# A change to a kernel

A Trainium2 kernel in raw Bass. Each change is traced through the code before it is run; then its result is given, and at the end why.

## The inputs

From the reference program:

~~~python
D_MODEL = 1024
BATCH = 1
SEQ = 512
DEPTH = 1
N_META = 16
ATT_HEADS = 8
ATT_HEAD_DIM = D_MODEL // 16
ATT_WIDTH = ATT_HEADS * ATT_HEAD_DIM
KV_LATENT = D_MODEL // 8
IDX_HEADS = 4
IDX_DIM = D_MODEL // 16
TOPK_MAX = 256
Q_BLOCK = 128
ML_HEADS = 4
ML_V_DIM = D_MODEL // 8
ML_QK_DIM = ML_V_DIM // 2
ML_WIDTH = ML_HEADS * ML_V_DIM
ML_CHUNK = 64
CONV_WIDTH = 4
GATE_SOFTCAP = 15.0
M_INIT = -1e30
D_FF = ((8 * D_MODEL // 3 + 255) // 256) * 256
LN_EPS = 1e-5
IN_SIZES = (ATT_WIDTH, KV_LATENT, IDX_HEADS * IDX_DIM, IDX_DIM, IDX_HEADS,
            2 * ML_HEADS * ML_QK_DIM, ML_WIDTH, ML_WIDTH, ML_HEADS, ML_HEADS)
D_IN = sum(IN_SIZES)
kernel_name = "hymba_dsa_mlstm_macaron_deepnorm"
_drawn_inputs = setup_inputs
def setup_inputs(seed: int = 0) -> dict:
    key = jax.random.key(seed)
    ks = jax.random.split(key, 24)
    beta = (8 * DEPTH) ** -0.25
    f32 = jnp.float32
    def nrm(k, shape, scale):
        return jax.random.normal(k, shape, f32) * scale
    return {
        "x": nrm(ks[0], (BATCH, SEQ, D_MODEL), 1.0),
        "meta_tokens": nrm(ks[1], (N_META, D_MODEL), 1.0),
        "ln1_g": 1.0 + nrm(ks[2], (DEPTH, D_MODEL), 0.02),
        "ln1_b": nrm(ks[3], (DEPTH, D_MODEL), 0.02),
        "ffn1_w_gate": nrm(ks[4], (DEPTH, D_MODEL, D_FF), D_MODEL ** -0.5),
        "ffn1_w_up": nrm(ks[5], (DEPTH, D_MODEL, D_FF), D_MODEL ** -0.5),
        "ffn1_w_down": nrm(ks[6], (DEPTH, D_FF, D_MODEL), D_FF ** -0.5 * beta),
        "w_in": nrm(ks[7], (DEPTH, D_MODEL, D_IN), D_MODEL ** -0.5),
        "w_uk": nrm(ks[8], (DEPTH, ATT_HEADS, ATT_HEAD_DIM, KV_LATENT), ATT_HEAD_DIM ** -0.5),
        "w_uv": nrm(ks[9], (DEPTH, ATT_HEADS, KV_LATENT, ATT_HEAD_DIM), KV_LATENT ** -0.5),
        "kv_norm_g": 1.0 + nrm(ks[10], (DEPTH, KV_LATENT), 0.02),
        "conv_w": nrm(ks[11], (DEPTH, CONV_WIDTH, 2 * ML_HEADS * ML_QK_DIM), CONV_WIDTH ** -0.5),
        "b_igate": nrm(ks[12], (DEPTH, ML_HEADS), 0.1),
        "b_fgate": jnp.linspace(3.0, 6.0, ML_HEADS, dtype=f32)[None, :] + nrm(ks[13], (DEPTH, ML_HEADS), 0.1),
        "ml_norm_g": 1.0 + nrm(ks[14], (DEPTH, ML_WIDTH), 0.02),
        "w_out": nrm(ks[15], (DEPTH, D_MODEL, D_MODEL), D_MODEL ** -0.5 * beta),
        "ln2_g": 1.0 + nrm(ks[16], (DEPTH, D_MODEL), 0.02),
        "ln2_b": nrm(ks[17], (DEPTH, D_MODEL), 0.02),
        "ffn2_w_gate": nrm(ks[18], (DEPTH, D_MODEL, D_FF), D_MODEL ** -0.5),
        "ffn2_w_up": nrm(ks[19], (DEPTH, D_MODEL, D_FF), D_MODEL ** -0.5),
        "ffn2_w_down": nrm(ks[20], (DEPTH, D_FF, D_MODEL), D_FF ** -0.5 * beta),
        "ln3_g": 1.0 + nrm(ks[21], (DEPTH, D_MODEL), 0.02),
        "ln3_b": nrm(ks[22], (DEPTH, D_MODEL), 0.02),
    }
def setup_inputs(seed=0):
    import zlib
    import numpy as np
    out = dict(_drawn_inputs(seed))
    spreads = {}
    factors = {'kv_norm_g': 8.0,
     'b_igate': 64.0,
     'ml_norm_g': 44.838,
     'ln2_g': 2.832,
     'ln2_b': 2.835,
     'ln3_g': 7.568,
     'ln3_b': 7.78}
    for name, (base, spread) in spreads.items():
        noise = np.random.default_rng([zlib.crc32(name.encode()), seed]).standard_normal(out[name].shape)
        drawn = base * np.exp(spread * noise) if base else spread * noise
        out[name] = __import__('jax').numpy.asarray(drawn.astype(out[name].dtype))
    for name, factor in factors.items():
        out[name] = (out[name] * factor).astype(out[name].dtype)
    return out
~~~

## The kernel

This version passes the check below. Parts that the changes do not touch are left out, as marked.

~~~python
from contextlib import ExitStack
import numpy as np
import concourse.bass as bass
from concourse import mybir
F32 = mybir.dt.float32
F32R = mybir.dt.float32r
ALU = mybir.AluOpType
ACT = mybir.ActivationFunctionType
AX = mybir.AxisListType
P = 128
D = 1024
KT = D // P
N_META = 16
SEQ = 512
T = N_META + SEQ
# ... lines 16 to 29 left out
START = [0] + [N_META + P * j for j in range(4)]
ROWS = [N_META] + [P] * 4
NT = len(START)
END = [s + r for s, r in zip(START, ROWS)]
# ... lines 34 to 36 left out
UW = 2048
HALF_W = UW // 2
HALF_FT = FT // 2
DOWN_W = HALF_FT * P
FFN_UNITS = FT + 2 * KT
MIX_UNITS = 14
UNIT0 = {0: 0, 2: FFN_UNITS + MIX_UNITS}
MIX0 = FFN_UNITS
N_PROJ = 10
LATE_UNITS = {1: 12, 3: 13, 5: 14}
GROUPS = 2 * (NT - 1)
VW = ML_DV + 2
V_G = [0, 16]
V_B = [8, 24]
# ... lines 51 to 56 stand in the diff
def build(nc, a, out):
    ctx = ExitStack()
    with ctx:
        def sb(name, shape, dt=F32, scope=ctx):
            return scope.enter_context(nc.sbuf_tensor(name, shape, dt))
        def sem(name):
            return ctx.enter_context(nc.semaphore(name))
        ps = ctx.enter_context(nc.psum_tensor("ps", [P, 8, 512], F32))
# ... lines 65 to 67 left out
        wraw = sb("wraw", [P, 2, UW])
        whi = sb("whi", [P, 2, UW], F32R)
        wlo = sb("wlo", [P, 2, UW], F32R)
        sil = sb("sil", [P, 2, T])
# ... lines 72 to 76 left out
        zsum, ssum = ht[:, 0, :], ht[:, 1, :]
        def cols(v, p):
            return halves(v) if p == 0 else v[:, N_META:T]
        def flat(v, p):
            return v if p == 0 else v[:, N_META:T]
        def bank(b, p):
            return pair(b) if p == 0 else ps[:, b, :]
# ... lines 84 to 87 left out
        def halves(v):
            return v.rearrange("p (b n) -> p b n", b=2)
        split_scope = ExitStack()
        xh = sb("xh", [P, KT, T], F32R, split_scope)
        xl = sb("xl", [P, KT, T], F32R, split_scope)
# ... lines 93 to 97 left out
        with ExitStack() as s:
# ... lines 99 to 102 left out
            cs = sb("cs", [P, NT, 256], F32, s)
# ... lines 104 to 131 left out
        bst3 = sil[:, 0, 0:4 * KT * 6].rearrange("p (j n) -> p j n", j=4)
        mv3 = sil[:, 0, 192:200].rearrange("p (j n) -> p j n", j=4)
        sd3, rstd3 = sil[:, 0, 200:204], sil[:, 0, 204:208]
        SC_OFF = [None] + [sum(END[1:j]) for j in range(1, NT)]
# ... lines 136 to 148 left out
        kw = sil[:, :, :].rearrange("p e t -> p (e t)")[:, 0:1024].rearrange("p (i f) -> p i f", i=4)
        e_arg, k_arg = sil[0:4, 0, :], sil[0:4, 1, :]
# ... lines 151 to 161 left out
        cmat = cs[:, :, 0:LAT]
# ... lines 163 to 176 left out
        w_lo = sem("w_lo")
        w_used = sem("w_used")
        F = []
        for p in range(3):
            names = ["gate_done", "silu_done", "mul_done", "hh_done", "hl_done"] if p != 1 else []
            names += ["z_done"]
            if p != 2:
                names += ["sq_done", "sums_done", "zsum_done", "stats_done", "mu2_done", "var_done", "varc_done",
                          "sd_done", "rstd_done", "sub_done", "norm_done", "hi_done", "aff_done", "split_done"]
            F.append({n: sem(f"{n}{p}") for n in names})
        half_done = sem("half_done")
        proj_evac = sem("proj_evac")
# ... lines 189 to 271 left out
        def filled(eng, use):
            if use % 2 == 0:
                eng.wait_ge(half_done, use // 2 + 1)
            else:
                eng.wait_ge(w_used, MIX0 + use // 2 + 1)
        def keys(r, n, b):
            return ps[0:r, b, 0:n] if n <= 512 else ps[0:r, b:b + 2, 0:n // 2]
        def like_keys(v, n):
            return v if n <= 512 else halves(v)
        def kview(w):
            return w[0].rearrange("(k p) n -> p k n", p=P)
        def slot3(t, s, n):
            return t[:, s, 0:(UW // n if n != P else UW // P) * n].rearrange("p (k n) -> p k n", n=n)
        @block.sync
        def _(sp):
# ... lines 287 to 292 left out
            def slot_free(u, first):
                if not first:
                    sp.wait_ge(w_lo, u - 1)
            def load_gate_up(p, s, f, u, first=False):
                slot_free(u, first)
                g, v = kview(a[f"ffn{p // 2 + 1}_w_gate"]), kview(a[f"ffn{p // 2 + 1}_w_up"])
                dst = wraw[:, s, :].rearrange("p (m k n) -> p m k n", m=2, n=P)
                if first and s == 0:
                    load_inputs(0)
                    sp.dma_start(dst[:, 0], g[:, :, bass.ts(f, P)]).then_inc(gate0_in, 16)
                    for k0 in (0, 4):
                        sp.dma_start(dst[:, 1, k0:k0 + 4], v[:, k0:k0 + 4, bass.ts(f, P)]).then_inc(raw_in[s], 16)
                    return
                sp.dma_start(dst[:, 0], g[:, :, bass.ts(f, P)]).then_inc(raw_in[s], 16)
                sp.dma_start(dst[:, 1], v[:, :, bass.ts(f, P)]).then_inc(raw_in[s], 16)
            def load_down(p, half, m, u):
                slot_free(u, False)
                w = kview(a[f"ffn{p // 2 + 1}_w_down"])
                dst = wraw[:, half, 0:DOWN_W].rearrange("p (k n) -> p k n", n=P)
# ... lines 312 to 314 left out
            def ffn(p):
                u0 = UNIT0[p]
# ... lines 317 to 322 left out
                with sp.Fori(1, FT // 2) as i:
                    for s in range(2):
                        load_gate_up(p, s, 2 * i + s, 2 * i + (u0 + s))
                for half in range(2):
                    load_down(p, half, 0, u0 + FT + half)
                if p == 2:
                    sp.wait_ge(w_used, u0 + FT)
                    sp.dma_start(gb[:, 0, :], a["ln3_g"].broadcast_to([P, D])).then_inc(gb_in, 16)
                    sp.dma_start(gb[:, 1, :], a["ln3_b"].broadcast_to([P, D])).then_inc(gb_in, 16)
                with sp.Fori(1, KT) as m:
                    for half in range(2):
                        load_down(p, half, m, 2 * m + (u0 + FT + half))
            def mixer():
                for n in range(MIX_UNITS):
                    u = MIX0 + n
                    s = u % 2
                    slot_free(u, False)
                    dst = slot3(wraw, s, 256)
                    if n == 1:
                        sp.dma_start(dst[:, :, 0:LAT], w_in[:, :, C_CKV:C_CKV + LAT]).then_inc(raw_in[s], 16)
                        sp.dma_start(dst[:, :, LAT:S_IF], w_in[:, :, C_KI:C_KI + S_IF - LAT]).then_inc(raw_in[s], 16)
                        sp.dma_start(dst[:, :, S_IF:256], w_in[:, :, C_IF:C_IF + 8]).then_inc(raw_in[s], 16)
# ... lines 345 to 347 left out
                    if n < N_PROJ:
                        c0 = {0: C_QI, 2: C_QA, 3: C_QA + 256, 4: C_QK, 5: C_QK + 256, 6: C_V, 7: C_V + 256,
                              8: C_O, 9: C_O + 256}[n]
                        src = w_in[:, :, c0:c0 + 256]
                    else:
                        src = w_out[:, :, (n - N_PROJ) * 256:(n - N_PROJ + 1) * 256]
                    for k0 in (0, 4):
                        sp.dma_start(dst[:, k0:k0 + 4, :], src[:, k0:k0 + 4, :]).then_inc(raw_in[s], 16)
            def load_mixer_params():
                sp.wait_ge(w_used, FFN_UNITS)
# ... lines 358 to 381 left out
        def _(pool):
# ... lines 383 to 392 left out
            def x_lo(k, hi_sem, n, done, p):
                pool.wait_ge(hi_sem, n)
                pool.tensor_tensor(flat(xl[:, k, :], p), flat(x[:, k, :], p), flat(xh[:, k, :], p).bitcast(F32), ALU.subtract)\
                    .then_inc(done, 1)
            def sums(p):
                s = F[p]
# ... lines 399 to 404 left out
                pool.memset(zsum, 0.0).then_inc(s["sums_done"], 1)
                pool.memset(ssum, 0.0).then_inc(s["sums_done"], 1)
                pool.wait_ge(s["sums_done"], 2)
                zs, ss = flat(zsum, p), flat(ssum, p)
                def add(m, sq_slot, n):
                    pool.wait_ge(s["z_done"], n)
                    pool.tensor_tensor(zs, zs, flat(x[:, m, :], p), ALU.add).then_inc(s["zsum_done"], 1)
                    pool.wait_ge(s["sq_done"], n)
                    pool.tensor_tensor(ss, ss, flat(sil[:, sq_slot, :], p), ALU.add).then_inc(s["sums_done"], 1)
# ... lines 414 to 423 left out
            def norm_lo(p):
                for k in range(KT):
                    x_lo(k, F[p]["aff_done"], k + 1, F[p]["split_done"], p)
            def mix_lo(n):
                u = MIX0 + n
                pool.wait_ge(w_hi, u + 1)
                pool.tensor_tensor(wlo[:, u % 2, :], wraw[:, u % 2, :], whi[:, u % 2, :].bitcast(F32), ALU.subtract)\
                    .then_inc(w_lo, 1)
            def mixer():
                pool.wait_ge(w_used, FFN_UNITS)
# ... lines 434 to 449 left out
                pool.wait_ge(w_lo, MIX0 + 2)
                mix_lo(2)
                mix_lo(3)
                for j in range(1, NT):
                    pool.wait_ge(acc_done, 4 * j)
                    d = sc[:, SC_OFF[j] + START[j]:SC_OFF[j] + END[j]]
                    pool.affine_select(out=d, in_=d, compare_op=ALU.is_ge, fill=-MASKED if j == 1 else MASKED, base=0,
                                       pattern=[[-1, P]], channel_multiplier=1).then_inc(idx_masked, 1)
                def causal_mask(j):
                    pool.wait_ge(bias_ready, j)
                    d = sc[:, SC_OFF[j] + START[j]:SC_OFF[j] + END[j]]
# ... lines 461 to 481 left out
                for h in range(ML_H):
                    pool.wait_ge(yml_hi, h + 1)
                    pool.tensor_tensor(xl[:, 4 + h, N_META:T], yml(h), xh[:, 4 + h, N_META:T].bitcast(F32),
                                       ALU.subtract)\
# ... lines 486 to 494 left out
            for i, q in enumerate(POOL_HALVES):
# ... lines 496 to 500 left out
        def _(act):
# ... lines 502 to 506 left out
            def hi(u, s, width, late, first=False):
                act.wait_ge(raw_in[s], landed(u, s, late))
                if not first:
                    act.wait_ge(w_used, u - 1)
                act.activation(whi[:, s, 0:width], wraw[:, s, 0:width], ACT.Copy).then_inc(w_hi, 1)
            def input_hi():
                for k in range(KT):
                    if k == 1:
                        act.wait_ge(gate0_in, 16)
                        act.activation(whi[:, 0, 0:HALF_W], wraw[:, 0, 0:HALF_W], ACT.Copy).then_inc(gate0_hi, 1)
                    if k == KT // 2:
                        act.wait_ge(raw_in[0], 32)
                        act.activation(whi[:, 0, HALF_W:UW], wraw[:, 0, HALF_W:UW], ACT.Copy).then_inc(w_hi, 1)
                    if k == KT - 2:
                        hi(1, 1, UW, False, first=True)
                    act.wait_ge(x_copied, k + 1)
                    act.activation(xh[:, k, :], x[:, k, :], ACT.Copy).then_inc(xin_hi, 1)
            def ffn(p):
                s, u0, late = F[p], UNIT0[p], p > 0
                def hidden(f, e, first):
                    act.wait_ge(s["gate_done"], f + 1)
                    if not first:
                        act.wait_ge(s["mul_done"], f - 1)
                    act.activation(cols(sil[:, e, :], p), bank(4 * e, p), ACT.Silu).then_inc(s["silu_done"], 1)
                    act.wait_ge(s["mul_done"], f + 1)
                    act.activation(flat(hh[:, f, :], p), flat(ht[:, e, :], p), ACT.Copy).then_inc(s["hh_done"], 1)
                hidden(0, 0, True)
                hi(u0 + 2, 0, UW, late)
                hidden(1, 1, True)
                with act.Fori(1, FT // 2 - 1) as i:
                    for e in range(2):
                        hi(2 * i + (u0 + 1 + e), 1 - e, UW, late)
                        hidden(2 * i + e, e, False)
                hi(u0 + FT - 1, 1, UW, late)
                hidden(FT - 2, 0, False)
                hi(u0 + FT, 0, DOWN_W, late)
                hidden(FT - 1, 1, False)
                hi(u0 + FT + 1, 1, DOWN_W, late)
                hi(u0 + FT + 2, 0, DOWN_W, late)
                with act.Fori(0, KT // 2 - 1) as i:
                    for e in range(2):
# ... lines 548 to 550 left out
                        hi(2 * m + (u0 + FT + 3), 1, DOWN_W, late)
                        hi(2 * m + (u0 + FT + 4), 0, DOWN_W, late)
# ... lines 553 to 556 left out
                hi(u0 + FT + 15, 1, DOWN_W, late)
                if p == 0:
                    hi(MIX0, 0, UW, late)
                    square(p, KT - 1, 1)
                    hi(MIX0 + 1, 1, UW, True)
# ... lines 562 to 564 left out
            def copy_rows(m, e):
                act.wait_ge(z_turned, m + 1)
                act.activation(zrow[:, :, bass.ts(m, P)], ps[:, 4 + e, :].rearrange("p (j c) -> p j c", j=4), ACT.Copy)\
                    .then_inc(z_copied, 1)
            def square(p, m, e):
                s = F[p]
                act.wait_ge(s["z_done"], m + 1)
                act.wait_ge(s["sums_done"], m + 1)
                act.activation(flat(sil[:, e, :], p), flat(x[:, m, :], p), ACT.Square).then_inc(s["sq_done"], 1)
# ... lines 574 to 580 stand in the diff
                    act.wait_ge(s["norm_done"], k + 1)
                    if k == 0:
                        act.wait_ge(vec_ready, 1)
                    g, b = vec[:, V_G[p] + k:V_G[p] + k + 1], vec[:, V_B[p] + k:V_B[p] + k + 1]
                    xk = flat(x[:, k, :], p)
                    act.activation(flat(xh[:, k, :], p), xk, ACT.Identity, bias=b, scale=g).then_inc(s["hi_done"], 1)
                    act.activation(xk, xk, ACT.Identity, bias=b, scale=g).then_inc(s["aff_done"], 1)
            def proj_out(n, src, dst, func=ACT.Copy):
                filled(act, n)
                act.activation(dst, src, func).then_inc(proj_evac, 1)
            def mixer():
                for c in range(2):
                    proj_out(c, ps[:, 2 * c, :], qi[:, c, N_META:T])
# ... lines 594 to 602 stand in the diff
                for c in range(2):
                    act.wait_ge(ki_turned, c + 1)
                    r = slice(64 * c, 64 * c + 64)
                    act.activation(kit[r, 0:END[3]], ps[r, 4 + 2 * c, 0:END[3]], ACT.Copy)
                    act.activation(kit[r, END[3]:T], ps[r, 5 + 2 * c, 0:P], ACT.Copy).then_inc(ki_ready, 1)
                proj_out(4, ps[:, 0, :], qa[:, 0, N_META:T])
                for k in range(4 * (NT - 1)):
# ... lines 610 to 613 left out
                    src = keys(ROWS[j], END[j], 4 + 2 * (k % 2))
                    dst = like_keys(sil[0:ROWS[j], k % 2, 0:END[j]], END[j])
                    act.activation(dst, src, ACT.Relu).then_inc(relu_done, 1)
# ... lines 617 to 622 left out
                act.activation(ct[:, 0:END[3]], ps[:, 4, 0:END[3]], ACT.Copy)
                act.activation(ct[:, END[3]:T], ps[:, 5, 0:P], ACT.Copy).then_inc(ct_ready, 1)
                hi(MIX0 + 4, 0, UW, False)
                for c in range(2):
                    proj_out(6 + c, ps[:, 2 * c, :], qa[:, 2 + c, N_META:T])
                hi(MIX0 + 5, 1, UW, True)
                act.wait_ge(pad_ready, 1)
                def qk_out(n):
                    for c in range(2):
                        proj_out(2 * n + c, pair(2 * c), halves(up[:, 2 * (n - 4) + c, CONV - 1:CONV - 1 + T]))
                    hi(MIX0 + n + 2, n % 2, UW, True)
                def v_out(n, part):
# ... lines 635 to 638 left out
                    else:
                        proj_out(2 * n + 1, ps[:, 2, 0:256].rearrange("p (h v) -> p h v", h=2),
                                 v1[:, 4, h0:h0 + 2, 0:ML_DV])
                        hi(MIX0 + n + 2, n % 2, UW, True)
# ... lines 643 to 650 left out
                def copy_num(j):
                    for c, b in ((0, 4), (1, 7)):
                        act.wait_ge(num_done, 2 * (j - 1) + c + 1)
                        act.activation(nums[:, c::2, j - 1, :], ps[:, b, 0:2 * VW].rearrange("p (h v) -> p h v", h=2),
                                       ACT.Copy).then_inc(num_copied, 1)
# ... lines 656 to 658 left out
                act.activation(tok[:, :, 0:4], tt[:, :, 0:4], ACT.Copy)
# ... lines 660 to 677 left out
                hi(MIX0 + 10, 0, UW, True)
# ... lines 679 to 683 left out
                hi(MIX0 + 11, 1, UW, True)
                copy_num(4)
                for h in range(ATT_H):
# ... lines 687 to 690 left out
                    act.activation(ql[:, h, N_META:T], ps[:, 4 + h % 4, :], ACT.Copy).then_inc(ql_ready, 1)
                attention()
                for m in range(KT):
                    square(1, m, m % 2)
                    if m in LATE_UNITS:
                        hi(MIX0 + LATE_UNITS[m], LATE_UNITS[m] % 2, UW, True)
                hi(UNIT0[2] + 1, 1, UW, True)
            def mlstm_hi(h):
                act.wait_ge(yml_ready, h + 1)
                act.activation(xh[:, 4 + h, N_META:T], yml(h), ACT.Copy).then_inc(yml_hi, 1)
            def attention():
                def exps(G, qs):
                    j, g = 1 + G // 2, G % 2
                    n = END[j]
                    for q in qs:
# ... lines 706 to 712 left out
                        act.activation(pbuf[G % 2][:, q, 0:n], sil[:, k % 2, 0:n], ACT.Exp,
                                       bias=nmax[:, j, h:h + 1], scale=ATT_SCALE,
                                       accum_out=rsum[:, j, h:h + 1]).then_inc(p_ready, 1)
                def copy_odd(G, tiles):
                    for i in tiles:
                        t = TP0[G] + i
                        if t % 2 == 1:
# ... lines 720 to 722 left out
                            act.activation(pt_flat[0:ROWS[i], 512:1024], ps[0:ROWS[i], 1, :], ACT.Copy)\
                                .then_inc(pt_odd, 1)
                late = None
                for G in range(GROUPS + 1):
# ... lines 727 to 735 left out
                    if G >= 1:
# ... lines 737 to 741 left out
                        act.activation(olt[g], ps[:, 3, :], ACT.Copy).then_inc(ol_ready, 1)
# ... lines 743 to 748 left out
            def att_hi(j):
                act.wait_ge(yt_turned, j)
                act.activation(xh[:, 0:4, START[j]:END[j]], ps[:, 2, :].rearrange("p (c r) -> p c r", c=4),
                               ACT.Copy).then_inc(ya_hi, 1)
# ... lines 753 to 760 left out
            for i, q in enumerate(POOL_HALVES):
                act.wait_ge(centred, q + 1)
                act.activation(half_row(zrow, q), half_row(zrow, q), ACT.Copy, scale=rstd3[:, q // 2:q // 2 + 1])\
                    .then_inc(scaled, 1)
        @block.tensor
        def _(pe):
            def split_product(s, col, k, b, first, last, data, p=0, passes=(0, 1, 2)):
                w_h, w_l = whi[:, s, col:col + P], wlo[:, s, col:col + P]
                a_h, a_l = data
                for n, (w, v) in enumerate(((w_h, a_h), (w_l, a_h), (w_h, a_l))):
                    if n in passes:
                        for e, width, mov in moving(v[:, k, :], p):
                            mm = pe.matmul(ps[:, b + e, 0:width], w, mov, start=(first and n == 0), stop=(last and n == 2))
                return mm
            X = (xh, xl)
            def turn(k):
# ... lines 777 to 779 left out
                if k % 4 == 0:
                    pe.wait_ge(rows_in[k // 4], 16 * 2)
                for j in range(NT):
                    dst = ps[:, b, START[j]:END[j]] if j < 4 else ps[:, b + 1, 0:P]
                    tp = pe.transpose(dst, xin[0:ROWS[j], j, k * P:(k + 1) * P], ident[0:ROWS[j], 0:ROWS[j]])
                tp.then_inc(x_turned, 1)
# ... lines 786 to 799 stand in the diff
                    for k in range(4):
                        turn(k)
                    pe.wait_ge(gate0_lo, 1)
                    first_unit(range(4), (0,))
                    pe.wait_ge(w_lo, 1)
                    first_unit((0, 1), (1,))
                    turn(4)
                    first_unit((2,), (1,))
                    turn(5)
                    first_unit((3,), (1,))
                    turn(6)
                    first_unit((4,), (0, 1))
                    turn(7)
                    first_unit((5, 6, 7), (0, 1))
# ... lines 814 to 820 stand in the diff
                        pe.wait_ge(s["mul_done"], f - 1)
                    for m in range(2):
# ... lines 823 to 829 stand in the diff
                def down(m, b, u):
                    for half in range(2):
                        pe.wait_ge(w_lo, u + (half + 1))
                        for k in range(HALF_FT):
                            kk = half * HALF_FT + k
                            if isinstance(m, int) and m == 0 and kk == FT - 1:
                                pe.wait_ge(s["hl_done"], FT)
                            mm = split_product(half, k * P, kk, b, kk == 0, kk == FT - 1, (hh, hl), p)
                        mm.then_inc(w_used, 1)
                        if p == 2 and half == 0 and not (isinstance(m, int) and m == 0):
                            turn_z(m - 1, 5 - b // 2, m)
                def turn_z(m, b, n):
                    pe.wait_ge(s["z_done"], n)
                    if not (isinstance(m, int) and m == 0):
                        pe.wait_ge(z_copied, m)
                    for j in range(4):
                        mm = pe.transpose(ps[:, b, j * P:(j + 1) * P], ht[:, b - 4, START[j + 1]:END[j + 1]], ident[:, :])
# ... lines 847 to 849 left out
                for m in range(2):
                    down(m, 2 * m, u0 + FT + 2 * m)
# ... lines 852 to 854 left out
                with pe.Fori(1, KT // 2) as i:
                    for e in range(2):
                        pe.wait_ge(s["z_done"], 2 * i + (e - 1))
                        down(2 * i + e, 2 * e, 4 * i + (u0 + FT + 2 * e))
                if p == 2:
                    turn_z(KT - 1, 5, KT)
            def keep_warm(n):
                for _ in range(n):
                    pe.matmul(ps[:, 0, 0:P], mean_w[:, :], mean_w[:, :], start=True, stop=True)
            def stats(p):
                s = F[p]
# ... lines 866 to 875 stand in the diff
                    mm.then_inc(s["stats_done"], 1)
            def by_feature(n, use, mc, p=0):
                u = MIX0 + n
                for k in range(KT):
                    mm = split_product(u % 2, k * 256 + mc * P, k, 2 * (use % 2), k == 0, k == KT - 1, X, p)
                mm.then_inc(w_used if use % 2 else half_done, 1)
            def by_token(dst, j, w_h, w_l):
                for k in range(KT):
                    t0 = START[j]
                    v_h, v_l = xh[:, k, t0:t0 + P], xl[:, k, t0:t0 + P]
                    for n, (v, w) in enumerate(((v_h, w_h(k)), (v_l, w_h(k)), (v_h, w_l(k)))):
                        mm = pe.matmul(dst, v, w, start=(k == 0 and n == 0), stop=(k == KT - 1 and n == 2))
                return mm
            def bank_pair_free(use):
                if use >= 2:
                    pe.wait_ge(proj_evac, use - 1)
            def unit(n, p=0):
                pe.wait_ge(w_lo, MIX0 + n + 1)
                for c in range(2):
                    bank_pair_free(2 * n + c)
                    by_feature(n, 2 * n + c, c, p)
            def unit_v(n):
                u = MIX0 + n
                s = u % 2
                pe.wait_ge(w_lo, u + 1)
                for j in range(NT):
                    if j in (0, 4):
                        bank_pair_free(2 * n + j // 4)
                    mm = by_token(ps[:, j // 2, (j % 2) * 256:(j % 2) * 256 + 256], j,
                                  lambda k: whi[:, s, k * 256:(k + 1) * 256], lambda k: wlo[:, s, k * 256:(k + 1) * 256])
# ... lines 906 to 921 stand in the diff
                for k in range(4):
                    q_a0(k)
                pe.wait_ge(proj_evac, 4)
                for c in range(2):
                    for j in range(NT):
                        b, o = (4 + 2 * c, START[j]) if j < 4 else (5 + 2 * c, 0)
                        c0 = S_KI - 64 * c
                        mm = pe.transpose(ps[:, b, o:o + ROWS[j]], cs[0:ROWS[j], j, c0:c0 + P], ident[0:ROWS[j], 0:ROWS[j]])
# ... lines 930 to 932 left out
                mm.then_inc(half_done, 1)
                pe.wait_ge(ki_ready, 2)
                bank_pair_free(5)
                for k in range(4 * (NT - 1)):
# ... lines 937 to 940 left out
                    cols = 1 if n <= 512 else 2
                    for e in range(cols):
                        w = n // cols
                        mm = pe.matmul(ps[0:ROWS[j], 4 + 2 * (k % 2) + e, 0:w], qi[r0:r0 + 64, h // 2, START[j]:END[j]],
                                       qi[r0:r0 + 64, 2, e * w:(e + 1) * w], start=True, stop=True)
                    mm.then_inc(idx_done, 1)
                    if k % 2 == 1:
                        kk = k // 2
                        mm = split_product((MIX0 + 2) % 2, kk * 256 + P, kk, 2, kk == 0, kk == KT - 1, X, 1)
                mm.then_inc(w_used, 1)
                pe.wait_ge(w_lo, MIX0 + 4)
                bank_pair_free(6)
# ... lines 953 to 955 left out
                for j in range(NT):
                    dst = ps[:, 4, START[j]:END[j]] if j < 4 else ps[:, 5, 0:P]
                    mm = pe.transpose(dst, cmat[0:ROWS[j], j, :], ident[0:ROWS[j], 0:ROWS[j]])
                mm.then_inc(ct_turned, 1)
                pe.wait_ge(gate_act, 1)
                def turn_rows(src, b):
                    for j in range(NT):
                        dst = ps[0:4, b, START[j]:END[j]] if j < 4 else ps[0:4, b + 1, 0:P]
                        mm = pe.transpose(dst, src[0:ROWS[j], j, 0:4], ident[0:ROWS[j], 0:ROWS[j]])
# ... lines 965 to 968 left out
                bank_pair_free(7)
# ... lines 970 to 972 left out
                for j in range(NT):
                    for c, src in ((0, ig_row), (4, b_row), (8, k_arg)):
                        mm = pe.transpose(ps[:, 6, 12 * j + c:12 * j + c + 4], src[:, START[j]:START[j] + P], ident[0:4, 0:4])
# ... lines 976 to 984 left out
                unit_v(6)
# ... lines 986 to 988 left out
                unit_v(7)
# ... lines 990 to 1013 left out
            def out_product(n, c, ks, first):
                m = 2 * (n - N_PROJ) + c
                s = (MIX0 + n) % 2
                if first:
                    pe.wait_ge(w_lo, MIX0 + n + 1)
                    if m >= 4:
                        pe.wait_ge(F[1]["z_done"], m - 3)
                for k in ks:
                    mm = split_product(s, k * 256 + c * P, k, 4 + m % 4, first and k == ks[0], not first and k == ks[-1], X, 1)
                if not first:
                    mm.then_inc(w_used if c else half_done, 1)
            def o_half(use, k0=0, k1=KT):
                n, c = 8 + (use - 16) // 2, use % 2
                if k0 == 0:
                    pe.wait_ge(w_lo, MIX0 + n + 1)
                    bank_pair_free(use)
                for k in range(k0, k1):
                    mm = split_product((MIX0 + n) % 2, k * 256 + c * P, k, 2 * c, k == 0, k == KT - 1, X, 1)
                if k1 == KT:
                    mm.then_inc(w_used if c else half_done, 1)
# ... lines 1034 to 1038 left out
            def turn_keys():
                pe.wait_ge(esp_ready, 2)
                pe.wait_ge(qk_ready, 4)
                for i in range(4):
                    for c in range(2):
                        o = (i % 2) * 256 + c * P
                        mm = pe.transpose(ps[0:ROWS[i], 4 + 3 * (i // 2), o:o + P], qk[:, 2 + c, START[i]:END[i]], ident[:, :])
# ... lines 1046 to 1049 left out
            def state_steps():
                pe.wait_ge(kw_ready, 4)
                pe.wait_ge(proj_evac, 16)
# ... lines 1053 to 1059 left out
            def scores(j):
# ... lines 1061 to 1064 left out
                for h in range(ML_H):
                    r0 = 64 * (h % 2)
                    mm = pe.matmul(ps[:, 5 + h % 2, (h // 2) * P:(h // 2 + 1) * P], qk[r0:r0 + 64, 2 + h // 2, START[j]:END[j]],
                                   qk[r0:r0 + 64, h // 2, START[j]:END[j]], start=True, stop=True)
# ... lines 1069 to 1097 left out
            def turn_mlstm():
                pe.wait_ge(proj_evac, 2 * N_PROJ)
# ... lines 1100 to 1104 left out
            def attention():
                def scores(k):
# ... lines 1107 to 1114 left out
                    for e in range(parts):
                        mm = pe.matmul(ps[:, 4 + 2 * (k % 2) + e, 0:w], ql[:, h, START[j]:END[j]],
                                       ct[:, e * w:(e + 1) * w], start=True, stop=True)
                    mm.then_inc(s_done, 1)
                def turn(G, i):
# ... lines 1120 to 1124 left out
                    for q in range(4):
                        mm = pe.transpose(ps[0:ROWS[i], t % 2, q * P:(q + 1) * P], pbuf[G % 2][:, q, START[i]:END[i]],
# ... lines 1127 to 1190 left out
        def _(dve):
# ... lines 1192 to 1196 left out
            def lo(u, s, width):
                dve.wait_ge(w_hi, u + 1)
                dve.tensor_tensor(wlo[:, s, 0:width], wraw[:, s, 0:width], whi[:, s, 0:width].bitcast(F32), ALU.subtract)\
                    .then_inc(w_lo, 1)
            def inputs():
                for k in range(KT):
                    b = 4 + 2 * (k % 2)
                    if k in (3, 4):
                        w = slice(0, HALF_W) if k == 3 else slice(HALF_W, UW)
                        dve.wait_ge(gate0_hi if k == 3 else w_hi, 1)
                        dve.tensor_tensor(wlo[:, 0, w], wraw[:, 0, w], whi[:, 0, w].bitcast(F32), ALU.subtract)\
                            .then_inc(gate0_lo if k == 3 else w_lo, 1)
# ... lines 1209 to 1211 left out
            def residual(p, m, b, c):
                if p == 1:
                    filled(dve, 2 * N_PROJ + m)
                else:
                    dve.wait_ge(w_used, 2 * m + (UNIT0[p] + FT + 2))
                z = cols(x[:, m, :], p)
                if p == 2 and not (isinstance(m, int) and m < 2):
                    dve.wait_ge(z_turned, m - 1)
                dve.scalar_tensor_tensor(ht[:, b // 2, N_META:T] if p == 2 else z, bank(b, p), c, z, ALU.mult, ALU.add)\
                    .then_inc(F[p]["z_done"], 1)
            def ffn(p):
                s, u0 = F[p], UNIT0[p]
                def hidden(f, e):
                    dve.wait_ge(w_used, f + (u0 + 1))
                    dve.wait_ge(s["silu_done"], f + 1)
                    dve.tensor_tensor(cols(ht[:, e, :], p), bank(4 * e + 2, p), cols(sil[:, e, :], p), ALU.mult)\
                        .then_inc(s["mul_done"], 1)
                    dve.wait_ge(s["hh_done"], f + 1)
                    dve.tensor_tensor(flat(hl[:, f, :], p), flat(ht[:, e, :], p), flat(hh[:, f, :], p).bitcast(F32), ALU.subtract)\
                        .then_inc(s["hl_done"], 1)
                if p == 0:
                    lo(u0 + 1, 1, UW)
                hidden(0, 0)
                lo(u0 + 2, 0, UW)
                hidden(1, 1)
                with dve.Fori(1, FT // 2 - 1) as i:
                    for e in range(2):
                        lo(2 * i + (u0 + 1 + e), 1 - e, UW)
                        hidden(2 * i + e, e)
                lo(u0 + FT - 1, 1, UW)
                hidden(FT - 2, 0)
                lo(u0 + FT, 0, DOWN_W)
                hidden(FT - 1, 1)
                lo(u0 + FT + 1, 1, DOWN_W)
                lo(u0 + FT + 2, 0, DOWN_W)
                for m in range(2):
# ... lines 1248 to 1250 left out
                    lo(2 * m + (u0 + FT + 3), 1, DOWN_W)
                    lo(2 * m + (u0 + FT + 4), 0, DOWN_W)
# ... lines 1253 to 1255 left out
                with dve.Fori(1, KT // 2 - 1) as i:
                    for e in range(2):
# ... lines 1258 to 1261 left out
                        lo(2 * m + (u0 + FT + 3), 1, DOWN_W)
                        lo(2 * m + (u0 + FT + 4), 0, DOWN_W)
# ... lines 1264 to 1266 left out
                lo(u0 + FT + 15, 1, DOWN_W)
                if p == 0:
                    lo(MIX0, 0, UW)
# ... lines 1270 to 1278 left out
            def norm_rows():
# ... lines 1280 to 1285 left out
                def centre(q):
                    v = half_row(zrow, q)
                    dve.scalar_tensor_tensor(v, v, mv3[:, q // 2, 0:1], gb[:, 0, (q % 2) * 512:(q % 2 + 1) * 512],
                                             ALU.subtract, ALU.mult).then_inc(centred, 1)
# ... lines 1290 to 1298 left out
                    centre(q)
                    if q - 1 not in POOL_HALVES:
                        finish(q - 1)
                finish(7)
            def norm(p):
                s = F[p]
# ... lines 1305 to 1315 stand in the diff
                centre(1)
                dve.wait_ge(s["sd_done"], 1)
                dve.reciprocal(var, flat(sil[:, 1, :], p)).then_inc(s["rstd_done"], 1)
                dve.wait_ge(s["rstd_done"], 1)
                for k in range(KT):
                    if 2 <= k + 1 < KT:
# ... lines 1322 to 1327 stand in the diff
                dve.wait_ge(par_in, 16 * 5)
                dve.tensor_tensor(gate[:, :, :], cs[:, :, S_IF:S_IF + 8], bg[:, :].unsqueeze(1).broadcast_to([P, NT, 8]), ALU.add)\
                    .then_inc(gate_in, 1)
                sq = qk_flat[:, 0:NT * LAT].rearrange("p (j c) -> p j c", j=NT)
                link(dve.tensor_tensor(sq, cmat, cmat, ALU.mult))
                link(dve.tensor_reduce(crms[:, 0, :], sq, AX.X, ALU.add))
# ... lines 1334 to 1339 left out
                for k in range(4 * (NT - 1)):
                    j, h = 1 + k // 4, k % 4
                    dst = sc[:, SC_OFF[j]:SC_OFF[j] + END[j]]
                    dve.wait_ge(relu_done, k + 1)
                    src = sil[:, k % 2, 0:END[j]]
                    if h == 0:
                        dve.tensor_scalar(dst, src, wi[:, j, 0:1], None, ALU.mult).then_inc(acc_done, 1)
                    else:
                        dve.wait_ge(acc_done, k)
                        dve.scalar_tensor_tensor(dst, src, wi[:, j, h:h + 1], dst, ALU.mult, ALU.add).then_inc(acc_done, 1)
            def drop_lowest():
                w = sc[:, SC_OFF[1]:SC_OFF[1] + END[1]]
                back = sil[:, 0, 0:END[1]]
# ... lines 1353 to 1368 left out
            def gate_rows():
# ... lines 1370 to 1378 left out
                link(dve.tensor_tensor(ig_row, ig_row, b_row, ALU.subtract))
                link(dve.tensor_tensor_scan(m_row, ig_row, ig_row, -1.0e30, ALU.max, ALU.max))
                link(dve.tensor_scalar(lf_row, m_row, -1.0, None, ALU.mult))
                for j in range(1, NT):
                    dve.tensor_scalar(e_arg[:, START[j]:END[j]], lf_row[:, START[j]:END[j]], m_row[:, START[j] - 1:START[j]],
                                      None, ALU.add)
                for j in range(NT):
                    dve.tensor_scalar(k_arg[:, START[j]:END[j]], ig_row[:, START[j]:END[j]], lf_row[:, END[j] - 1:END[j]],
                                      None, ALU.add)
                dve.scalar_tensor_tensor(b_row, b_row, -1.0, m_row, ALU.mult, ALU.subtract).then_inc(row_ready, 1)
            def convolve():
                for c in range(4):
                    dve.wait_ge(proj_evac, 8 + c + 1)
                    for t in range(CONV):
                        tap = vec[:, V_CONV + 4 * t + c:V_CONV + 4 * t + c + 1]
                        src = up[:, c, t:t + T]
                        if t == 0:
                            ins = dve.tensor_scalar(qk[:, c, :], src, tap, None, ALU.mult)
                        else:
                            ins = dve.scalar_tensor_tensor(qk[:, c, :], src, tap, qk[:, c, :], ALU.mult, ALU.add)
# ... lines 1399 to 1433 left out
            def mlstm():
# ... lines 1435 to 1465 left out
                for h in range(ML_H):
                    for j in range(4):
                        q = h * 4 + j
                        v = nums[:, h, j, 0:ML_DV]
                        ins = dve.tensor_scalar(v, v, mv[:, q, 0:1], mls[:, 2, q:q + 1], ALU.subtract, ALU.mult)
# ... lines 1471 to 1477 left out
            def attention():
                def masked(k):
# ... lines 1480 to 1486 left out
                    dst, msk = (like_keys(v, n) for v in (sil[:, k % 2, 0:n], sc[:, SC_OFF[j]:SC_OFF[j] + n]))
                    dve.tensor_tensor_reduce(dst, keys(P, n, 4 + 2 * (k % 2)), msk, 1.0, -3.0e38, ALU.add, ALU.max,
# ... lines 1489 to 1501 left out
                def att_lo(j):
                    dve.wait_ge(ya_hi, j)
                    dve.tensor_tensor(xl[:, 0:4, START[j]:END[j]], ps[:, 2, :].rearrange("p (c r) -> p c r", c=4),
                                      xh[:, 0:4, START[j]:END[j]].bitcast(F32), ALU.subtract).then_inc(ya_lo, 1)
# ... lines 1506 to 1530 left out
                            att_lo(late)
                        late = last_tile if (G - 1) % 2 else None
                    if G < 4:
                        select(4, 8 + 2 * G, 10 + 2 * G)
                normalise(late)
                att_lo(late)
# ... lines 1537 to 1543 stand in the diff
            select(2)
            dve.wait_ge(tok_ready, 1)
            arguments(0)
            arguments(1)
            convolve()
            decayed_queries()
# ... lines 1550 to 1552 left out
            select(3)
            states()
            mlstm()
            attention()
            for m in range(KT):
                residual(1, m, 4 + m % 4, 1.0 / ALPHA)
# ... lines 1559 to 1565 stand in the diff
        "kv_norm_g", "conv_w", "b_igate", "b_fgate", "ml_norm_g", "w_out", "ln2_g", "ln2_b",
        "ffn2_w_gate", "ffn2_w_up", "ffn2_w_down", "ln3_g", "ln3_b"]
def kernel(**inputs):
    import concourse.bacc as _bacc
    from concourse.bass_utils import run_bass_kernel_spmd as _run
    nc = _bacc.Bacc("TRN2", target_bir_lowering=False, num_devices=1)
# ... lines 1572 to 1580 left out
~~~

## The check

Each version is built for the chip and then run in the instruction-level simulator with its race detector on. The run must end, and the outputs must be finite and agree with the reference within bounds. A version can fail by a data race, a semaphore race, a deadlock, NaN or inf, wrong values, a read of memory that it has not written, or a refusal by the build. The simulator fills memory that was never written with NaN and refuses most reads of bytes that still belong to an earlier tile.

## Change 1, to the kernel above

~~~diff
--- before.py
+++ after.py
@@ -51,6 +51,9 @@
 V_MLG, V_CONV = 32, 36
 NV = V_CONV + CONV * 4
 WARM_START, WARM_NORM = 10, 32
+STREAM_K = 4
+MEAN_BANK, VAR_BANK = (4, 5), (6, 3)
+TOKEN_BANKS = (1, 3, 6, 7)
 MASKED, TAKEN, UNPICKED = -2.0e38, -3.0e38, -1.0e30
 ABSENT = 3.2e38
 DROPS = END[1] - TOPK
@@ -574,7 +577,7 @@
             def norm(p):
                 s = F[p]
                 act.wait_ge(s["stats_done"], 1)
-                act.activation(cols(sil[:, 0, :], p), bank(4, p), ACT.Square).then_inc(s["mu2_done"], 1)
+                act.activation(cols(sil[:, 0, :], p), bank(MEAN_BANK[p], p), ACT.Square).then_inc(s["mu2_done"], 1)
                 act.wait_ge(s["varc_done"], 1)
                 act.activation(flat(sil[:, 1, :], p), flat(sil[:, 0, :], p), ACT.Sqrt).then_inc(s["sd_done"], 1)
                 for k in range(KT):
@@ -594,9 +597,12 @@
                 hi(MIX0 + 2, 0, UW, False)
                 for n, (j0, j1) in ((2, (0, 4)), (3, (4, 5))):
                     filled(act, n)
-                    src = ps[:, 0:2, :] if n == 2 else ps[:, 2, 0:256]
-                    dst = cs[:, j0:j1, :].rearrange("p j n -> p (j n)")
-                    act.activation(halves(dst) if n == 2 else dst, src, ACT.Copy).then_inc(proj_evac, 1)
+                    if n == 2:
+                        act.activation(cs[:, 0, :], ps[:, 1, 0:256], ACT.Copy)
+                        act.activation(cs[:, 1, :], ps[:, 3, 0:256], ACT.Copy)
+                        act.activation(cs[:, 2:4, :], ps[:, 6:8, 0:256], ACT.Copy).then_inc(proj_evac, 1)
+                    else:
+                        act.activation(cs[:, 4, :], ps[:, 2, 0:256], ACT.Copy).then_inc(proj_evac, 1)
                 hi(MIX0 + 3, 1, UW, True)
                 act.wait_ge(c_ms, 1)
                 act.activation(crms[:, 1, :], crms[:, 0, :], ACT.Sqrt).then_inc(c_sd, 1)
@@ -786,14 +792,15 @@
             def ffn(p):
                 s, u0 = F[p], UNIT0[p]
                 x_hi, x_ready = (xin_hi, x_split) if p == 0 else (F[1]["hi_done"], F[1]["split_done"])
-                def first_unit(ks, ms):
+                def first_unit(ks, ms, fs=(0,)):
                     for k in ks:
                         for passes, done in (((0, 1), x_hi), ((2,), x_ready)):
                             pe.wait_ge(done, k + 1)
-                            for m in ms:
-                                mm = split_product(0, m * KT * P + k * P, k, 2 * m, k == 0, k == KT - 1, X, p, passes)
-                                if k == KT - 1 and passes == (2,):
-                                    mm.then_inc(w_used if m else s["gate_done"], 1)
+                            for f in fs:
+                                for m in ms:
+                                    mm = split_product(f, m * KT * P + k * P, k, 4 * f + 2 * m, k == 0, k == KT - 1, X, p, passes)
+                                    if k == KT - 1 and passes == (2,):
+                                        mm.then_inc(w_used if m else s["gate_done"], 1)
                 if p == 0:
                     pe.wait_ge(const_ready, 2)
                     keep_warm(WARM_START)
@@ -814,7 +821,10 @@
                     pe.wait_ge(x_copied, KT)
                 else:
                     pe.wait_ge(w_lo, u0 + 1)
-                    first_unit(range(KT), (0, 1))
+                    first_unit(range(STREAM_K), (0, 1))
+                    pe.wait_ge(w_lo, u0 + 2)
+                    first_unit(range(STREAM_K), (0, 1), (1,))
+                    first_unit(range(STREAM_K, KT), (0, 1), (0, 1))
                 def gate_up(f, u, e):
                     pe.wait_ge(w_lo, u + 1)
                     if not isinstance(f, int):
@@ -823,7 +833,8 @@
                         for k in range(KT):
                             mm = split_product(e, m * KT * P + k * P, k, 4 * e + 2 * m, k == 0, k == KT - 1, X, p)
                         mm.then_inc(w_used if m else s["gate_done"], 1)
-                gate_up(1, u0 + 1, 1)
+                if p == 0:
+                    gate_up(1, u0 + 1, 1)
                 with pe.Fori(1, FT // 2) as i:
                     for e in range(2):
                         gate_up(2 * i + e, 2 * i + (u0 + e), e)
@@ -866,10 +877,10 @@
                 pe.wait_ge(s["sums_done"], KT + 1)
                 if p == 0:
                     pe.wait_ge(vec_ready, 1)
-                for b, v in ((4, zsum), (6, ssum)):
+                for b, v in ((MEAN_BANK[p], zsum), (VAR_BANK[p], ssum)):
                     for e, width, mov in moving(v, p):
                         pe.matmul(ps[:, b + e, 0:width], mean_w[:, :], mov, start=True, stop=False)
-                for b, v, done in ((4, x[:, KT - 1, :], "z_done"), (6, sil[:, (KT - 1) % 2, :], "sq_done")):
+                for b, v, done in ((MEAN_BANK[p], x[:, KT - 1, :], "z_done"), (VAR_BANK[p], sil[:, (KT - 1) % 2, :], "sq_done")):
                     pe.wait_ge(s[done], KT)
                     for e, width, mov in moving(v, p):
                         mm = pe.matmul(ps[:, b + e, 0:width], mean_w[:, :], mov, start=False, stop=True)
@@ -906,16 +917,36 @@
                     if j >= 3:
                         mm.then_inc(half_done if j == 3 else w_used, 1)
             def mixer():
-                s = MIX0 % 2
+                def first_features(ks):
+                    for k in ks:
+                        for passes, done in (((0, 1), "hi_done"), ((2,), "split_done")):
+                            pe.wait_ge(F[0][done], k + 1)
+                            for c in range(2):
+                                mm = split_product(MIX0 % 2, k * 256 + c * P, k, 2 * c, k == 0, k == KT - 1, X, 1, passes)
+                                if k == KT - 1 and passes == (2,):
+                                    mm.then_inc(w_used if c else half_done, 1)
+                def first_tokens(ks):
+                    sl = (MIX0 + 1) % 2
+                    for k in ks:
+                        w_h, w_l = (v[:, sl, k * 256:(k + 1) * 256] for v in (whi, wlo))
+                        pe.wait_ge(F[0]["split_done"], k + 1)
+                        for j, b in enumerate(TOKEN_BANKS):
+                            t0 = START[j]
+                            v_h, v_l = xh[:, k, t0:t0 + P], xl[:, k, t0:t0 + P]
+                            for n, (v, w) in enumerate(((v_h, w_h), (v_l, w_h), (v_h, w_l))):
+                                mm = pe.matmul(ps[:, b, 0:256], v, w, start=(k == 0 and n == 0), stop=(k == KT - 1 and n == 2))
+                    return mm
                 pe.wait_ge(w_lo, MIX0 + 1)
-                for k in range(KT):
-                    for passes, done in (((0, 1), "hi_done"), ((2,), "split_done")):
-                        pe.wait_ge(F[0][done], k + 1)
-                        for c in range(2):
-                            mm = split_product(s, k * 256 + c * P, k, 2 * c, k == 0, k == KT - 1, X, 1, passes)
-                            if k == KT - 1 and passes == (2,):
-                                mm.then_inc(w_used if c else half_done, 1)
-                unit_v(1)
+                first_features(range(STREAM_K))
+                pe.wait_ge(w_lo, MIX0 + 2)
+                first_tokens(range(STREAM_K))
+                for k in range(STREAM_K, KT):
+                    first_features((k,))
+                    mm = first_tokens((k,))
+                mm.then_inc(half_done, 1)
+                bank_pair_free(3)
+                by_token(ps[:, 2, 0:256], NT - 1, lambda k: whi[:, (MIX0 + 1) % 2, k * 256:(k + 1) * 256],
+                         lambda k: wlo[:, (MIX0 + 1) % 2, k * 256:(k + 1) * 256]).then_inc(w_used, 1)
                 pe.wait_ge(w_lo, MIX0 + 3)
                 bank_pair_free(4)
                 q_a0 = lambda k: split_product((MIX0 + 2) % 2, k * 256, k, 0, k == 0, k == KT - 1, X, 1)
@@ -1305,11 +1336,11 @@
                 eps = EPS / ALPHA ** 2
                 def centre(k):
                     z = cols(x[:, k, :], p)
-                    dve.tensor_tensor(z, z, bank(4, p), ALU.subtract).then_inc(s["sub_done"], 1)
+                    dve.tensor_tensor(z, z, bank(MEAN_BANK[p], p), ALU.subtract).then_inc(s["sub_done"], 1)
                 var = flat(sil[:, 0, :], p)
                 dve.wait_ge(s["stats_done"], 2)
                 dve.wait_ge(s["mu2_done"], 1)
-                dve.tensor_tensor(cols(sil[:, 0, :], p), bank(6, p), cols(sil[:, 0, :], p), ALU.subtract).then_inc(s["var_done"], 1)
+                dve.tensor_tensor(cols(sil[:, 0, :], p), bank(VAR_BANK[p], p), cols(sil[:, 0, :], p), ALU.subtract).then_inc(s["var_done"], 1)
                 dve.wait_ge(s["var_done"], 1)
                 dve.tensor_scalar(var, var, eps, eps, ALU.add, ALU.max).then_inc(s["varc_done"], 1)
                 centre(0)
@@ -1322,6 +1353,8 @@
                         centre(k + 1)
                     dve.wait_ge(s["sub_done"], k + 1)
                     dve.tensor_tensor(flat(x[:, k, :], p), flat(x[:, k, :], p), var, ALU.mult).then_inc(s["norm_done"], 1)
+                    if k == STREAM_K - 1:
+                        lo(MIX0 + 1 if p == 0 else UNIT0[2] + 1, 1, UW)
             def index_scores():
                 dve.wait_ge(proj_evac, 4)
                 link(dve.tensor_scalar(wi[:, :, :], cs[:, :, S_WI:S_WI + 4], IDX_SCALE, None, ALU.mult))
@@ -1537,7 +1570,6 @@
             inputs()
             ffn(0)
             norm(0)
-            lo(MIX0 + 1, 1, UW)
             index_scores()
             drop_lowest()
             gate_rows()
@@ -1559,7 +1591,6 @@
                 if m in LATE_UNITS:
                     lo(MIX0 + LATE_UNITS[m], LATE_UNITS[m] % 2, UW)
             norm(1)
-            lo(UNIT0[2] + 1, 1, UW)
             ffn(2)
             norm_rows()
 _INS = ["x", "meta_tokens", "ln1_g", "ln1_b", "ffn1_w_gate", "ffn1_w_up", "ffn1_w_down", "w_in", "w_uk", "w_uv",
~~~

### Trace

1. The diff, hunk by hunk.
 - Constants: `STREAM_K = 4`, `MEAN_BANK = (4, 5)`, `VAR_BANK = (6, 3)`, `TOKEN_BANKS = (1, 3, 6, 7)`.
 - ACT `norm`: the mean is squared from `MEAN_BANK[p]`.
 - ACT `mixer`: unit 1 is evacuated into `cs` from banks 1, 3, 6 and 7, then bank 2.
 - PE `first_unit`: gains `fs`, slot `f`, banks `4*f+2*m`.
 - PE `ffn(2)`: units 0 and 1 are interleaved over k; `gate_up(1, ...)` remains for p == 0 only.
 - PE `stats`: new banks for p = 1.
 - PE `mixer`: `first_features` and `first_tokens` are interleaved and `unit_v(1)` is replaced.
 - DVE `norm`: new banks, and a `lo` after k = 3.
 - DVE main: the two `lo` calls after the norms are removed.

2. Statistics for p = 1 go to banks 5 and 3. Can the first matmul into bank 5 meet a residual still reading it? `residual(1, m, 4 + m % 4, ...)` reads bank 5 for m = 1 and 5. `stats` first does `pe.wait_ge(s["sums_done"], KT + 1)`, a value of 9: two memsets plus seven `ssum` adds. The seventh add follows a wait on `z_done` 7, so residuals 0 to 6 are complete. Residual 7 reads bank 7, which `stats(1)` does not touch.

3. Bank 3 was last seen in attention: `act.activation(olt[g], ps[:, 3, :], ACT.Copy)`. The squares follow `attention()` on ACT, and Pool's add waits for `sq_done`; `sums_done` 9 therefore lies behind that copy. The Trainium skill's PSUM page states that ScalarE's queue is strict FIFO, so the chain holds. For p = 1 `bank(b, p)` is a single bank, so mean and variance occupy only 5 and 3. All three readers (`Square`, `centre`, the variance subtraction) use the same constants.

4. For p = 0 the mean fills 4 and 5, the variance 6 and 7. `first_tokens` writes 6 and 7. Is the variance still unread? Its first matmul waits `F[0]["split_done"]` 1. That follows `aff_done` 1, `norm_done` 1, `rstd_done` and `var_done`, so bank pair 6 has been read. The mean in 4 and 5 is needed until `centre(7)`, and neither the features (0, 2) nor the tokens (1, 3, 6, 7) write there. Banks 1 and 3 belonged to the down pairs, whose residuals ended before `stats_done`. The first later writer of 4 is the ki transpose, behind `pe.wait_ge(proj_evac, 4)`. No bank overlap here.

5. Could the moved `lo` starve PE in the mixer? PE runs features k = 0..3, needing `hi_done` and `split_done` up to 4, then waits `w_lo` at `MIX0 + 2`. DVE issues `norm_done` 4 and then `lo(MIX0 + 1, 1, UW)`. That waits `w_hi` at `MIX0 + 2`, given by ACT's `hi(MIX0 + 1, 1, UW, True)` at the end of `ffn(0)`, before ACT's norm. That `hi` waits `w_used` of `MIX0`, given by the last down half. After `lo`, DVE continues with k = 4..7 and PE follows. `hi` having waited `w_used` also proves `wlo` slot 1 free of its former unit. Pool's `mix_lo(2)` waits `w_lo` of `MIX0 + 2`, so counts stay in order. No cycle exists.

6. Semaphore values in the mixer at k = 7: features c = 0 give `half_done` 1 and c = 1 gives `w_used` `MIX0 + 1`. The last token matmul gives `half_done` 2. ACT's `filled` asks for 1, `MIX0 + 1`, 2 and `MIX0 + 2` for uses 0 to 3, which match. `bank_pair_free(3)` waits `proj_evac` 2, so bank 2 has been copied to `qi[:, 1]` before the j = 4 product starts there. That product covers rows 400 to 527 and gives `w_used` `MIX0 + 2`. `hi(MIX0 + 2, 0, ...)` waits `MIX0 + 1`, after slot 0's last reader; `hi(MIX0 + 3, 1, ...)` waits `MIX0 + 2`, after slot 1's.

7. The accumulation groups stay open together in banks 0, 2, 1, 3, 6 and 7. The PSUM page warns that one group's `first_mm` clears the bits of another in the same bank; here every open group has its own bank. Each starts at k == 0, n == 0, and adds the same three terms as `by_token`. The k subsets 0..3 and 4..7 cover all eight once.

8. Evacuation: `cs[:, 0, :]` from bank 1, `cs[:, 1, :]` from 3, `cs[:, 2:4, :]` from `ps[:, 6:8, 0:256]`, both [128, 2, 256]; `cs[:, 4, :]` from bank 2. That matches `enumerate(TOKEN_BANKS)`. All four token banks wait on `half_done` 2. Only the third copy increments, but the queue is FIFO and the `cs` readers wait `proj_evac` 4. PE's next writes are to bank 0 after `proj_evac` 3, then 4 to 7 after 4. Fully covered.

9. `ffn(2)`: f = 1 lands in banks 4 and 6 while DVE still centres from bank 5. Residuals of banks 4 and 6 (m = 4, 6) ended before `stats`. Do 0, 2, 4, 6 spill? `bank(4 * e, p)` reads one bank for p = 2, and `moving` carries the same p through the retained path; its lines are left out. At k = 7, third pass, the order is f0 m0 `gate_done` 1, f0 m1 `w_used` u0+1, f1 m0 `gate_done` 2, f1 m1 u0+2. These equal the old counts; the Fori then begins at f = 2 as before.

10. Could Silu of f = 0 overwrite `sil[:, 0]`, which holds the reciprocal `var`? It needs `gate_done` 1, which needs `split_done` 8, after `norm_done` 8. Safe. DVE's `lo(UNIT0[2] + 1, 1, UW)` waits `w_hi` from `hi(UNIT0[2] + 1, 1, UW, True)`, issued before ACT's `norm(1)`. Unit 52's `lo` is the late unit at m = 5, so `w_lo` reaches u0+1 then u0+2, as PE expects. For p = 0, `lo(u0 + 1, ...)` in `ffn` and `gate_up(1, ...)` both remain.

11. Names: the removed `s = MIX0 % 2` has no later printed use in PE's `mixer`; a few of its lines are left out. The generator building `w_h, w_l` is unpacked at once. No new SBUF is allocated.

12. Nothing found breaks an order, a count or a bank. The riskiest new access is the token accumulation in banks 6 and 7, which held the p = 0 variance; `pe.wait_ge(F[0]["split_done"], k + 1)` closes it. Next is bank 2's reuse, closed by `bank_pair_free(3)`. The forecast is a pass.

Verdict before the run: it passes the check (chance of passing: 90 in 100).

### Result

The version passed the check. It also gave the right result on a Trainium2 chip.

## Why change 1 passed

A near version failed with a data race:

~~~text
PsumBankConflict: PSUM bank conflict (core 0): DVE READ(ps) and the earlier PE WRITE(ps) both use PSUM bank 7, partitions 0-31, and nothing orders them: the earlier instruction is PE instruction #4635 and engine DVE is only synchronized with PE instructions through #4633.
Prior Instruction I-4062 :  PE Matmult out=[dt.float32@ps_set+3584:[[4096, 128], [1, 512]]] in=[dt.float32@ht_set+544:[[1056, 128], [1, 512]], dt.float32@mean_w_set:[[128, 128], [1, 128]]] start_tensor_calc=True stop_tensor_calc=False tile_size=(128, 128) tile_position=(0, 0) 
[cut]
~~~

From that version to this one:

~~~diff
--- before.py
+++ after.py
@@ -53,5 +53,5 @@
 WARM_START, WARM_NORM = 10, 32
 STREAM_K = 4
-MEAN_BANK = (4, 5)
+MEAN_BANK, VAR_BANK = (4, 5), (6, 3)
 TOKEN_BANKS = (1, 3, 6, 7)
 MASKED, TAKEN, UNPICKED = -2.0e38, -3.0e38, -1.0e30
@@ -599,5 +599,6 @@
                     filled(act, n)
                     if n == 2:
-                        act.activation(cs[:, 0:2, :], ps[:, 1:4:2, 0:256], ACT.Copy)
+                        act.activation(cs[:, 0, :], ps[:, 1, 0:256], ACT.Copy)
+                        act.activation(cs[:, 1, :], ps[:, 3, 0:256], ACT.Copy)
                         act.activation(cs[:, 2:4, :], ps[:, 6:8, 0:256], ACT.Copy).then_inc(proj_evac, 1)
                     else:
@@ -877,9 +878,8 @@
                 if p == 0:
                     pe.wait_ge(vec_ready, 1)
-                b0 = MEAN_BANK[p]
-                for b, v in ((b0, zsum), (b0 + 2, ssum)):
+                for b, v in ((MEAN_BANK[p], zsum), (VAR_BANK[p], ssum)):
                     for e, width, mov in moving(v, p):
                         pe.matmul(ps[:, b + e, 0:width], mean_w[:, :], mov, start=True, stop=False)
-                for b, v, done in ((b0, x[:, KT - 1, :], "z_done"), (b0 + 2, sil[:, (KT - 1) % 2, :], "sq_done")):
+                for b, v, done in ((MEAN_BANK[p], x[:, KT - 1, :], "z_done"), (VAR_BANK[p], sil[:, (KT - 1) % 2, :], "sq_done")):
                     pe.wait_ge(s[done], KT)
                     for e, width, mov in moving(v, p):
@@ -1341,5 +1341,5 @@
                 dve.wait_ge(s["stats_done"], 2)
                 dve.wait_ge(s["mu2_done"], 1)
-                dve.tensor_tensor(cols(sil[:, 0, :], p), bank(MEAN_BANK[p] + 2, p), cols(sil[:, 0, :], p), ALU.subtract).then_inc(s["var_done"], 1)
+                dve.tensor_tensor(cols(sil[:, 0, :], p), bank(VAR_BANK[p], p), cols(sil[:, 0, :], p), ALU.subtract).then_inc(s["var_done"], 1)
                 dve.wait_ge(s["var_done"], 1)
                 dve.tensor_scalar(var, var, eps, eps, ALU.add, ALU.max).then_inc(s["varc_done"], 1)
~~~

The easiest place to break was the second normalisation's statistics. For p = 1, `residual(1, m, 4 + m % 4, ...)` reads banks 4 to 7, and the last, m = 7, reads bank 7. `stats` starts after `pe.wait_ge(s["sums_done"], KT + 1)`, a value of 9: two memsets plus seven adds, whose `z_done` and `sq_done` waits cover residuals 0 to 6. The wait for `z_done` at `KT` comes after the first two start matmuls. So, as far as the residuals' reads go, of banks 4 to 7 the start matmuls may use any except 7.

The near version computed `b0 + 2` with `b0 = MEAN_BANK[p]`, which is 5 + 2 = 7 for p = 1. Its message shows that matmul: `ps_set+3584` is 7 × 512, bank 7; the moving operand `ht_set+544` is `ssum` from `N_META`, and `start_tensor_calc=True` with `stop_tensor_calc=False` marks the first pass. The DVE read is likely residual 7; the message cuts off its instruction. That DVE is synchronised with PE only through #4633 fits residual 7's own PE wait.

`VAR_BANK = (6, 3)` puts the variance in bank 3, outside 4 to 7. Its last printed reader, `olt[g]`, precedes the ACT squares on one in-order queue. `MEAN_BANK[1] = 5` was read by residuals 1 and 5, both covered. That two engines on one bank and quadrant must be ordered is the PSUM page's rule and the message's.

The trace in hindsight. The forecast was right. Step 2 decided it: "Residual 7 reads bank 7, which `stats(1)` does not touch" names exactly the hazard that the near version met, and its count of 9 = 2 + 7 recounts correctly. Step 3 closes bank 3 by the `olt[g]` copy, though parts of the attention code are left out, so that this is bank 3's last reader rests on the printed lines. Step 9 relies on `moving`, also left out, as it says. Steps 5 and 10 place `hi` before ACT's `norm` by an order that is not printed. The passing run settles the interleaved groups and the moved `lo` for the simulator; the chip result stands separately, as reported.

To carry over. When a change moves PSUM work to another bank, list that bank's last readers and check that the wait before the first start matmul covers each one, the final loop trip included, since a count of 9 here reaches only seven of eight residuals.
